# A change to a kernel

A Trainium2 kernel in Tile. Each change is traced through the code before it is run; then its result is given, and at the end why.

## The inputs

From the reference program:

~~~python
D_MODEL = 1024
BATCH = 1
SEQ = 256
DEPTH = 2
EPS = 1e-6
HG_HEADS = 4
HG_HEAD_DIM = 128
HG_DIM = HG_HEADS * HG_HEAD_DIM
GLA_HEADS = 4
GLA_DK = 64
GLA_DV = 128
GLA_KDIM = GLA_HEADS * GLA_DK
GLA_VDIM = GLA_HEADS * GLA_DV
GLA_RANK = 16
GLA_TAU = 16.0
LA_CHUNK = 64
NSA_HEADS = 8
NSA_KV_GROUPS = 2
NSA_REP = NSA_HEADS // NSA_KV_GROUPS
NSA_DH = 64
NSA_DIM = NSA_HEADS * NSA_DH
NSA_KV_DIM = NSA_KV_GROUPS * NSA_DH
CMP_STRIDE = 16
CMP_BLK = 2 * CMP_STRIDE
CMP_HID = 128
SLC_BLK = 64
N_SEL = 16
WIN = 512
Q_BLOCK = 128
ROPE_THETA = 500000.0
ROT_DIM = NSA_DH // 4
N_BRANCH = 3
FF_DIM = ((8 * D_MODEL // 3 + 255) // 256) * 256
IN_SPLITS = (HG_DIM, HG_DIM, HG_DIM, HG_DIM,
             GLA_KDIM, GLA_KDIM, GLA_VDIM, GLA_RANK, GLA_VDIM,
             NSA_DIM, NSA_KV_DIM, NSA_KV_DIM, NSA_KV_DIM, NSA_KV_DIM, NSA_KV_DIM, NSA_KV_DIM,
             3 * NSA_HEADS,
             N_BRANCH * D_MODEL)
IN_COLS = sum(IN_SPLITS)
GRID_W = 64
CTX_LEN = 256
def setup_inputs(seed=0):
    out = dict(first_inputs(seed))
    for name, value in second_inputs(seed + 1).items():
        if name != "x":
            out[name + "_2"] = value
    return out
def setup_inputs(seed=0):
    import zlib
    import numpy as np
    out = dict(_drawn_inputs(seed))
    spreads = {}
    factors = {'hg_lb': 3.184,
     'hg_norm_g': 4.668,
     'gla_norm_g': 4.327,
     'cmp_pos_k': 8.0,
     'ctx_2': 3.136,
     'norm1_g_2': 5.924,
     'norm2_g_2': 4.432,
     'pool_b_2': 7.49,
     'pool_ls_2': 7.775,
     'attn_qg_2': 8.0,
     'attn_kg_2': 8.0,
     'moe_brg_2': 8.0,
     'moe_bre_2': 8.0}
    for name, (base, spread) in spreads.items():
        noise = np.random.default_rng([zlib.crc32(name.encode()), seed]).standard_normal(out[name].shape)
        drawn = base * np.exp(spread * noise) if base else spread * noise
        out[name] = __import__('jax').numpy.asarray(drawn.astype(out[name].dtype))
    for name, factor in factors.items():
        out[name] = (out[name] * factor).astype(out[name].dtype)
    return out
~~~

## The kernel

This version passes the check below. Parts that the changes do not touch are left out, as marked.

~~~python
import numpy as np
import concourse.bass as bass
import concourse.tile as tile
from concourse import mybir
from concourse.masks import make_identity
F32 = mybir.dt.float32
F32R = mybir.dt.float32r
BF = mybir.dt.bfloat16
I32 = mybir.dt.int32
AF = mybir.ActivationFunctionType
ALU = mybir.AluOpType
AX = mybir.AxisListType
PSUM = bass.MemoryType.PSUM
T = 256
D = 1024
KT = 8
FF = 2816
NEG = -float(2.0 ** 100)
EPS = 1e-6
C1 = 0.7978845608028654
def _cols():
    o = {}
    s = 0
    for n, w in (("hq", 512), ("hf", 512), ("hi", 512), ("hog", 512), ("gq", 256), ("gk", 256), ("gv", 512),
                 ("glr", 16), ("gog", 512), ("nq", 512), ("nkc", 128), ("nvc", 128), ("nks", 128), ("nvs", 128),
                 ("nkw", 128), ("nvw", 128), ("ngate", 24), ("mgate", 3072)):
        o[n] = np.arange(s, s + w)
        s += w
    return o
def _order():
    c = _cols()
    cat = np.concatenate
    nq = c["nq"].reshape(2, 4, 64).transpose(1, 0, 2).reshape(-1)
    fm = cat([c["nks"], c["nkw"], c["nkc"], c["nvc"], nq, c["hq"], c["hf"], c["gk"], c["gq"]])
    mg = c["mgate"].reshape(3, 4, 256).transpose(1, 0, 2).reshape(-1)
    ng = c["ngate"].reshape(2, 4, 3).transpose(1, 0, 2).reshape(-1)
    return cat([fm, mg]), cat([c["nvs"], c["nvw"]]), [ng, c["glr"]], [c["hi"], c["hog"], c["gv"], c["gog"]]
def _blocks(w):
    k, m = w.shape[0] // 128, w.shape[1] // 128
    b = w.reshape(k, 128, m, 128).transpose(1, 2, 0, 3).reshape(128, m * k // 16, 2048)
    return b.transpose(1, 0, 2)
def _kt(w):
    k, n = w.shape
    return w.reshape(k // 128, 128, n).transpose(1, 0, 2)
def _vec(v):
    return v.reshape(-1, 128).T
VOFF = {}
def _pack(inp):
# ... lines 49 to 59 left out
    def gu(l):
        w = np.stack([g["w_ffn_gate"][l].reshape(D, 22, 128), g["w_ffn_up"][l].reshape(D, 22, 128)], 2)
        return _blocks(w.reshape(D, 2 * FF))
# ... lines 63 to 66 left out
    def c1(w):
        return w.reshape(16, 128, 128).transpose(1, 0, 2).reshape(128, -1)
# ... lines 69 to 73 left out
    def add(name, a):
        nonlocal off
        VOFF[name] = off
        vs.append(a)
        off += a.shape[1]
# ... lines 79 to 89 left out
    for l in range(2):
# ... lines 91 to 93 left out
        add(f"rb_{l}", np.tile(np.concatenate([g["moe_brg_2"][l], g["moe_bre_2"][l]])[None], (128, 1)))
# ... lines 95 to 98 left out
    for nm in ("q", "k"):
        v = g[f"attn_{nm}g_2"][0]
        add(nm + "g", np.stack([np.tile(v, 2), np.tile(v[perm], 2)], 1))
# ... lines 102 to 119 left out
def _consts():
# ... lines 121 to 128 left out
    R = np.zeros((128, 128), f)
# ... lines 130 to 148 left out
    c["cqk"] = np.stack([np.tile(cm[i * 128:i * 128 + 128], (1, 2)) for i in range(2)], 1).reshape(128, 64)
# ... lines 150 to 166 left out
    R = np.zeros((128, 128), f)
# ... lines 168 to 186 left out
    c["iota"] = np.tile(np.arange(64, dtype=f)[None], (128, 1))
    c["tok"] = p.astype(f)[:, None]
    c["us"] = (p[:, None] < p[None]).astype(f)
    c["pr"] = np.tile(np.concatenate([np.arange(4, 0, -1), np.arange(16, 0, -1)]).astype(f)[None], (128, 1))
    c["e1"] = np.tile(np.arange(16, dtype=f)[None], (128, 1))
# ... lines 192 to 196 left out
    def cat(ks):
        off = {}
        s = 0
        for k in ks:
            off[k] = (s, c[k].shape[1])
            s += c[k].shape[1]
        return np.ascontiguousarray(np.concatenate([c[k] for k in ks], 1).astype(f)), off
# ... lines 204 to 208 left out
class Prog:
    def __init__(self, tc, a, out, ctx, dbg=None):
        self.tc, self.nc, self.a, self.out, self.dbg, self.ctx = tc, tc.nc, a, out, dbg, ctx
        P = lambda name, bufs, **k: ctx.enter_context(tc.tile_pool(name=name, bufs=bufs, **k))
        self.const = P("const", 1)
        self.stg = P("stg", 3)
# ... lines 215 to 224 left out
        self.wx, self.nsp = None, 0
        self.setup()
    def pools(self, ctx):
        return lambda name, bufs, **k: ctx.enter_context(self.tc.tile_pool(name=name, bufs=bufs, **k))
    def pools1(self, ctx):
        P = self.pools(ctx)
# ... lines 231 to 242 left out
        self.zb = self.c1.tile([128, 128], BF, name="zb")
        nc.vector.memset(self.zb, 0.0)
        self.rst = self.c1.tile([128, 512], BF, name="rst")
# ... lines 246 to 248 left out
        for k, (s, w) in a["_off"]["mk"].items():
            t = self.t1()[:, :w]
            nc.gpsimd.dma_start(t, a["mk"][:, s:s + w])
            self.mb[k] = self.c1.tile([128, w], BF, name=k + "b")
            nc.vector.tensor_copy(self.mb[k], t)
        self.lb = self.c1.tile([128, 3, 4], F32, name="lbt")
# ... lines 255 to 259 left out
        self.kcz = self.c1.tile([128, 2, 32], F32, name="kcz")
        nc.gpsimd.memset(self.kcz, 0.0)
        self.vc = self.c1.tile([64, 2, 65], F32, name="vc")
# ... lines 263 to 265 left out
        self.VSW = self.c1.tile([128, 2, 4, 65], F32, name="vsw")
        nc.gpsimd.memset(self.VSW[:, :, :, 64:65], 1.0)
        self.NMr = self.c1.tile([128, 256], F32R, name="nmr")
# ... lines 269 to 271 left out
    def consts(self, k, pool):
        t = pool.tile([128, self.a[k].shape[1]], F32, name="cst_" + k)
        self.nc.gpsimd.dma_start(t, self.a[k])
        return {n: t[:, s:s + w] for n, (s, w) in self.a["_off"][k].items()}
    def t4(self, dt=F32):
        return self.a4.tile([128, 4, 256], dt, tag="a4", name="a4")
    def t2(self, dt=F32):
        return self.a2.tile([128, 2, 256], dt, tag="a2", name="a2")
    def t1(self, dt=F32):
        return self.a1.tile([128, 256], dt, tag="a1", name="a1")
    def mm(self):
        return self.pmm.tile([128, 2, 256], F32, tag="mm", name="mm")
    def mx(self):
        return self.pmx.tile([128, 512], F32, tag="mx", name="mx")
    def small(self, shape, tag, dt=F32, bufs=None):
        return self.sm.tile(shape, dt, tag=tag, name=tag, **({"bufs": bufs} if bufs else {}))
    def dump(self, name, ap):
        if self.dbg is not None and name in self.dbg:
            self.nc.sync.dma_start(self.dbg[name], ap)
    def setup(self):
        nc, a = self.nc, self.a
        vec = self.const.tile([128, a["vec"].shape[1]], F32, name="vec")
        nc.gpsimd.dma_start(vec, a["vec"])
        self.v = lambda name, i, n=1: vec[:, VOFF[name] + i:VOFF[name] + i + n]
        self.idf = self.const.tile([128, 128], F32, name="idf")
        make_identity(nc, self.idf)
        self.idr = self.const.tile([128, 128], F32R, name="idr")
        nc.vector.tensor_copy(self.idr, self.idf)
        self.idb = self.const.tile([128, 128], BF, name="idb")
        nc.vector.tensor_copy(self.idb, self.idf)
        self.one = self.const.tile([128, 8, 2], F32, name="one")
# ... lines 303 to 306 left out
        self.MV = self.const.tile([128, 2, 48, 2], F32, name="MV")
        self.sc = self.const.tile([128, 8, 32], F32, name="sc")
# ... lines 309 to 315 left out
        self.onb = self.const.tile([128, 128], BF, name="onb")
        nc.vector.memset(self.onb, 1.0)
        self.usb = self.const.tile([128, 128], BF, name="usb")
# ... lines 319 to 321 left out
    def load(self, src, n=2048):
        t = self.stg.tile([128, 2048], F32, tag="stg", name="stg")
        if self.gate:
            self.nc.gpsimd.tensor_copy(t[:, :1], self.gate.pop())
        self.nc.sync.dma_start(t[:, :n], src)
        return t
    def load2(self, src):
        t = self.st2.tile([128, 1024], F32, tag="st2", name="st2")
        self.nc.gpsimd.dma_start(t, src)
        return t
    def split(self, t, n=1024):
        nc = self.nc
        self.nsp += 1
        if self.wx and self.nsp % 3 == 0:
            hi, lo = (self.wx.tile([128, 1024], F32R, tag=t, name=t) for t in ("xhi", "xlo"))
        else:
            hi = self.whp.tile([128, 1024], F32R, tag="whi", name="whi")
            lo = self.wlp.tile([128, 1024], F32R, tag="wlo", name="wlo")
        nc.scalar.activation(hi[:, :n], t, AF.Copy)
        nc.vector.tensor_sub(lo[:, :n], t, hi[:, :n])
        return hi, lo
    def stream(self, src):
        st = {"c": None, "h": None}
        def get(i):
            c, h, b = i // 16, i // 8, i % 8
            if st["c"] != c:
                st["c"], st["t"] = c, self.load(src[c])
            if st["h"] != h:
                o = (h % 2) * 1024
                st["h"], st["w"] = h, self.split(st["t"][:, o:o + 1024])
            return tuple(z[:, b * 128:b * 128 + 128] for z in st["w"])
        return get
    def halves(self, src, n):
        if self.early:
            yield from self.early.pop(0)
            return
        t = self.load(src, 2 * n)
        for h in range(2):
            yield self.split(t[:, h * n:h * n + n], n)
    def prod(self, out, get, i0, xs, first=True, last=True):
        nc = self.nc
        n = len(xs)
        for k, (xh, xl) in enumerate(xs):
            hi, lo = get(i0 + k)
            nc.tensor.matmul(out, hi, xh, start=first and k == 0, stop=False)
            nc.tensor.matmul(out, hi, xl, start=False, stop=False)
            nc.tensor.matmul(out, lo, xh, start=False, stop=last and k == n - 1)
    def split_act(self, src, hi, lo, scale=1.0):
        nc = self.nc
        nc.scalar.activation(hi, src, AF.Copy, scale=scale)
        if isinstance(scale, float) and scale == 1.0:
            nc.vector.tensor_sub(lo, src, hi)
        else:
            nc.vector.scalar_tensor_tensor(lo, src, scale, hi, op0=ALU.mult, op1=ALU.subtract)
    def rsqrt(self, v):
        nc = self.nc
# ... lines 378 to 383 left out
        for i in range(3):
            nc.vector.tensor_mul(t, y, y)
            nc.vector.scalar_tensor_tensor(t, t, -0.5, v, op0=ALU.mult, op1=ALU.mult)
            nc.vector.scalar_tensor_tensor(v if i == 2 else y, t, 1.5, y, op0=ALU.add, op1=ALU.mult)
        return v
    def rms(self, x, n=1):
        nc = self.nc
        ps = self.mx()[:, :2 * n].rearrange("p (n i) -> p n i", n=n)
# ... lines 392 to 404 left out
    def spread(self, r):
        pb = self.mx()[:, :256]
        for i in range(2):
            self.nc.tensor.matmul(pb[:, i * 128:i * 128 + 128], r[:, i:i + 1].to_broadcast([128, 128]), self.idf,
                                  start=True, stop=True)
        return pb
    def norm(self, x):
        v = self.small([128, 2], "nv")
        self.nc.vector.tensor_scalar(v, self.rms(x)[:, 0], EPS, None, op0=ALU.add)
        return self.spread(self.rsqrt(v))
    def norm_h(self, x, gname):
        nc = self.nc
        hh = self.hp.tile([128, KT, 256], F32R, tag="hh", name="hh")
        hl = self.hp.tile([128, KT, 256], F32R, tag="hl", name="hl")
# ... lines 419 to 425 left out
        self.r = self.rp.tile([128, 256], F32, tag="rr", name="rr")
        nc.scalar.copy(self.r, self.spread(v[:, 0]))
        return [(hh[:, k], hl[:, k]) for k in range(KT)]
    def bc(self, m, n):
        return m.rearrange("p (o t) -> p o t", o=1).to_broadcast([m.shape[0], n, m.shape[1]])
    def pair(self, get, i, h):
        ps = self.mm()
        for j in range(2):
            self.prod(ps[:, j], get, 8 * i + 8 * j, h)
        self.fill()
        return ps
    def fill(self):
        next(self.todo, None)
    def rows(self, hs, h, W, wide):
        nc = self.nc
        ps = [self.mm().rearrange("p a b -> p (a b)")[:, :W] for i in range(2)]
        for hf, (hi, lo) in enumerate(hs):
# ... lines 443 to 452 left out
    def values(self, l, c, h, half):
        hs = (z for q in range(2) for z in self.halves(self.a["w_tm"][l, 2 * c + q], 1024))
        V = self.a4.tile([128, 2, 512], F32, tag="a4", name="V")
        for i, ps in enumerate(self.rows(hs, h, 512, 2)):
            self.nc.scalar.activation(V[:, i], ps, AF.Copy, scale=self.rt[:, half, i:i + 1])
        return V
    def gates(self, l, c, h):
        nc = self.nc
        hs = (z for q in range(2) for z in self.halves(self.a["w_tm"][l, 2 * c + q], 1024))
        G = self.a4.tile([128, 2, 512], F32, tag="a4", name="G")
        for i, ps in enumerate(self.rows(hs, h, 512, 2)):
            nc.scalar.activation(G[:, i], ps, AF.Tanh, scale=self.rt[:, 1, i:i + 1])
            nc.vector.scalar_tensor_tensor(G[:, i], G[:, i], 1.0, ps, op0=ALU.add, op1=ALU.mult)
        return G
    def mixer(self, l, x):
# ... lines 468 to 470 left out
        qk = self.q8.tile([128, 8, 256], F32, tag="q8", name="qk")
# ... lines 472 to 474 left out
        Q = self.t4()
# ... lines 476 to 482 left out
        XF = self.t4()
        for c in range(2):
            nc.vector.tensor_mul(XF[:, 2 * c:2 * c + 2], self.pair(fm, 12 + 2 * c, h), self.bc(self.r, 2))
        P = self.hgrn(l, Q, XF)
        ps = self.rows(self.halves(a["w_nv"][l], 1024), h, 256, 4)
# ... lines 488 to 490 left out
        hi, lo = self.split(self.load(a["w_sm"][l], KT * 48)[:, :KT * 48], KT * 48)
        ps = self.mm()[:48, 0]
        for k, (xh, xl) in enumerate(h):
# ... lines 494 to 497 left out
        gz = self.q8.tile([64, 256], F32, tag="gz", name="gz")
# ... lines 499 to 501 left out
        V = self.values(l, 0, h, 1)
        G = self.gates(l, 1, h)
# ... lines 504 to 508 left out
        P = self.gla(l, q, k, gz, att[1])
        V = self.values(l, 2, h, 0)
        G = self.gates(l, 3, h)
# ... lines 512 to 516 left out
        def gates(mp):
            for b in range(3):
                t = self.mg.tile([128, 2, 256], F32, tag="mg", name="mg")
                nc.vector.tensor_mul(t, self.pair(fm, 20 + 6 * mp + 2 * b, h), self.bc(self.r, 2))
                nc.scalar.activation(t, t, AF.Tanh, scale=0.5)
                gate[mp, b] = t
        def branch(mp):
# ... lines 524 to 533 left out
            m = self.a4.tile([128, 2, 2, 256], F32R, tag="a4", name="m")
# ... lines 535 to 548 left out
    def level(self, q, k, b, B, nt, scale=1.0):
        nc = self.nc
        H = B // 2
# ... lines 552 to 567 left out
    def cross(self, q, k, b, nt, scale=1.0):
        nc = self.nc
        e = self.t2()
        qe = e.rearrange("p a b -> p (a b)")[:, :nt * 128].rearrange("p (n b) -> p n b", b=128)
        nc.scalar.activation(qe, b[:, :nt, 128:], AF.Exp, scale=scale)
        nc.vector.tensor_mul(qe, qe, q[:, :nt, 128:])
        e = self.t2()
        ke = e.rearrange("p a b -> p (a b)")[:, :nt * 128].rearrange("p (n b) -> p n b", b=128)
        nc.vector.tensor_sub(ke, b[:, :nt, 127:128].to_broadcast([128, nt, 128]), b[:, :nt, :128])
        nc.scalar.activation(ke, ke, AF.Exp, scale=scale)
        nc.vector.tensor_mul(ke, ke, k[:, :nt, :128])
        return qe, ke
    def diag(self, q, k, b, B, nt, tile, scale=1.0):
# ... lines 581 to 583 left out
        X, E = tile(), tile()
# ... lines 585 to 588 left out
        nc.scalar.activation(E, X, AF.Exp, scale=scale)
        nc.scalar.activation(X, X, AF.Exp, scale=-scale)
# ... lines 591 to 593 left out
    def logsig(self, E):
        nc = self.nc
        nc.scalar.activation(E, E, AF.Exp, scale=-1.0)
        nc.scalar.activation(E, E, AF.Ln, bias=1.0)
    def hgrn(self, l, Q, X):
        nc = self.nc
        E = self.t4()
        LF = self.t4()
        K = self.t4()
        nc.scalar.activation(E, X, AF.Abs)
        nc.vector.tensor_scalar(LF, X, 0.0, None, op0=ALU.min)
# ... lines 605 to 623 left out
        P1 = self.mg.tile([128, 4, 128], F32, tag="mg", name="P1")
# ... lines 625 to 644 left out
        ps = self.mx().rearrange("p (h t) -> p h t", h=4)
# ... lines 646 to 649 left out
    def gla(self, l, q, k, gz, nf):
        nc, a = self.nc, self.a
        ps = self.mx().rearrange("p (j t) -> p j t", j=2)
        E = self.t2()
        LF = self.t2()
# ... lines 655 to 668 left out
        P1 = self.mg.tile([128, 4, 128], F32, tag="mg", name="P1")
        PP = P0.rearrange("p (j r) t -> p j r t", r=2)
# ... lines 671 to 684 left out
    def lin_out(self, l, P, V, G, gname):
# ... lines 686 to 712 left out
        for c in range(2):
            pt = self.mx().rearrange("p (h t) -> p h t", h=2)
            y = self.a4.tile([128, 2, 2, 256], F32R, tag="a4", name="y")
# ... lines 716 to 723 left out
    def nsa_keys(self, l, qk):
        nc, a = self.nc, self.a
        cw1 = []
        for i in range(4):
            w = self.a4.tile([128, 1024], F32, tag="a4", name="cw1")
# ... lines 729 to 768 left out
        xg, u = self.t1()[:, :128], self.t1()[:, :128]
# ... lines 770 to 774 left out
        nc.vector.scalar_tensor_tensor(xg, u, 1.0, xg, op0=ALU.add, op1=ALU.mult)
# ... lines 776 to 790 left out
        MX = self.small([128, 2, 8, 3], "mxt")
# ... lines 792 to 819 left out
    def nsa_rows(self, l, att, gz):
# ... lines 821 to 829 left out
        PC = [self.t2(), self.t2()]
# ... lines 831 to 838 left out
        Y = self.t4().rearrange("p a b -> p (a b)").rearrange("p (i g j d) -> p i g j d", i=2, g=2, j=4)
        for j in range(4):
            PT = {}
# ... lines 842 to 875 left out
        for c in range(2):
# ... lines 877 to 881 left out
            y = self.a4.tile([128, 2, 2, 256], F32R, tag="a4", name="y")
            self.split_act(ps, y[:, 0], y[:, 1])
            for k in range(2):
                ys.append((y[:, 0, k], y[:, 1, k]))
        return ys
    def ffn(self, l, x):
# ... lines 888 to 891 left out
        for m in range(22):
            if m % 2 == 0:
                t = self.a4.tile([128, 2, 2, 256], F32R, tag="a4", name="hid")
# ... lines 895 to 901 left out
            self.split_act(s, t[:, 0, m % 2], t[:, 1, m % 2], 0.5)
            hid.append((t[:, 0, m % 2], t[:, 1, m % 2]))
        dn = self.stream(a["w_dn"][l])
        for mp in range(4):
# ... lines 906 to 913 left out
    def pools_a(self, ctx):
        P = self.pools(ctx)
        self.ca = P("ca", 1)
        self.pmx = P("pmx2", 5, space=PSUM)
        self.pad = P("pad2", 3, space=PSUM)
        self.st2 = None
        self.a2 = P("a2b", 12)
        self.mg = P("mgb", 6)
    def pools_m(self, ctx):
        P = self.pools(ctx)
        self.pmm = P("pmm3", 3, space=PSUM)
        self.pmx = P("pmx3", 5, space=PSUM)
        self.wx = P("wx", 2)
        self.b8 = P("b8", 6)
        self.b4 = P("b4", 3)
        self.a2 = P("a2c", 3)
    def pools_b(self, ctx):
        P = self.pools(ctx)
        self.cb = P("cb", 1)
        self.b8 = P("b8b", 9)
        self.b4 = P("b4b", 5)
        self.pmm = P("pmm4", 2, space=PSUM)
        self.pmx = P("pmx4", 2, space=PSUM)
        self.pms = P("pms", 3, space=PSUM)
        self.pmo = P("pmo", 1, space=PSUM)
        self.a2 = P("a2d", 6)
        self.c.update(self.consts("c2", self.cb))
        self.on1 = self.cb.tile([128, 128], F32, name="on1")
        self.nc.vector.memset(self.on1, 1.0)
    def pools_n(self, ctx):
        P = self.pools(ctx)
        self.w2 = P("w2", 7)
        self.cb = P("cn", 1)
        self.b8 = P("b8n", 4)
        self.b4 = P("b4n", 2)
        self.a2 = P("a2n", 3)
        self.pmm = P("pmm5", 2, space=PSUM)
        self.pmx = P("pmx5", 2, space=PSUM)
        self.pmo = P("pmo5", 4, space=PSUM)
        self.on1 = self.cb.tile([128, 128], F32, name="on1")
        self.nc.vector.memset(self.on1, 1.0)
    def adaln(self, l, cs):
        nc, a = self.nc, self.a
        old = None
        for c in list(cs) + [None]:
            ps = self.pad.tile([128, 512], F32, tag="ad", name="ad")
            if c is not None:
                if self.st2 is None:
                    t = self.load(a["w_mod"][l, c])
                    ws = [t[:, :1024], t[:, 1024:]]
                else:
                    ws = [self.load2(a["w_mod"][l, c][:, hf * 1024:hf * 1024 + 1024]) for hf in range(2)]
                for hf in range(2):
                    w = ws[hf].rearrange("p (k n) -> p k n", k=4)
                    for k in range(4):
                        nc.tensor.matmul(ps[32 * k:32 * k + 32, :256], self.sc[:, hf * 4 + k], w[:, k], start=hf == 0,
                                         stop=hf == 1)
            if old is not None:
                o, S = old
# ... lines 973 to 977 left out
            if c is not None:
                S = self.as_.tile([128, 256], F32, tag="as", name="as")
# ... lines 980 to 982 left out
    def mv(self, l, which, seg):
        return self.MV[:, l, which * 8:which * 8 + 8, seg]
    def gain(self, l, gname, which, seg):
        G = self.small([128, 8], "gain")
        self.nc.vector.scalar_tensor_tensor(G, self.mv(l, which, seg), 1.0, self.v(gname, 0, 8), op0=ALU.add,
                                            op1=ALU.mult)
        return G
    def modulate(self, x, l, gname, which, seg, sink):
        nc = self.nc
        G = self.gain(l, gname, which + 1, seg)
        sh = self.mv(l, which, seg)
        r = self.norm(x)
        for kt in range(KT):
            t = self.t1()
            nc.vector.scalar_tensor_tensor(t, x[:, kt], G[:, kt:kt + 1], r, op0=ALU.mult, op1=ALU.mult)
            sink(kt, t, sh[:, kt:kt + 1])
    def ms(self):
        return self.pms.tile([128, 512], F32, tag="ms", name="ms")
    def e8(self, dt=F32):
        return self.b8.tile([128, 8, 256], dt, tag="b8", name="b8")
    def e4(self, shape, dt=F32):
        return self.b4.tile(shape, dt, tag="b4", name="b4")
    def pool(self, x, seg, r, G, src, fin=None):
        nc, a = self.nc, self.a
        A = self.small([128, 2, 8], "pA")
# ... lines 1008 to 1010 left out
        for g in range(4):
# ... lines 1012 to 1015 left out
            pa = self.mg.tile([128, 2, 272], F32, tag="mg", name="pa")
# ... lines 1017 to 1029 left out
            for lev in range(g + 1):
                nx = self.mg.tile([128, 2, 272], F32, tag="mg", name="nx")
# ... lines 1032 to 1052 left out
    def tokens(self, x, l, seg, per, sink):
        nc = self.nc
        G = self.gain(l, f"m2_{l}", 4, seg)
# ... lines 1056 to 1076 left out
        self.R[l, seg] = self.route(l, lg, seg, per)
        yield
    def context(self):
        nc = self.nc
        xc = self.q8.tile([128, KT, 256], F32, tag="q8", name="xc")
# ... lines 1082 to 1085 left out
        def src(g):
            w, iv = (self.t2().rearrange("p a b -> p (a b)") for _ in range(2))
            iv = iv[:, :256]
            nc.gpsimd.dma_start(w, self.a["pw"][g])
            nc.gpsimd.dma_start(iv, self.a["inv"][:, g * 256:g * 256 + 256])
            return w, iv
        yield from self.pool(xc, 1, r, self.gain(0, "m1_0", 1, 1), src)
        nc.gpsimd.dma_start(self.xcd, xc.rearrange("p k t -> p (k t)"))
        def sink(g, ps):
            hi, lo = self.t2(F32R), self.t2(F32R)
            self.split_act(ps, hi, lo)
            for w, z in enumerate((hi, lo)):
                nc.gpsimd.dma_start(self.tokd[w].rearrange("p (i n) -> p i n", i=2)[:, :, g * 256:g * 256 + 256], z)
        yield from self.tokens(xc, 0, 1, 128, sink)
    def latent(self, x):
        nc = self.nc
        w = self.ca.tile([128, 4, 512], F32, name="pw")
        iv = self.ca.tile([128, 4, 256], F32, name="inv")
# ... lines 1104 to 1106 left out
        r, r0, G = self.last_norm(x)
        yield from self.pool(x, 0, r, G, lambda g: (w[:, g], iv[:, g]), (self.v("fin", 0, 8), r0))
        def sink(g, ps):
            s = slice(g * 256, g * 256 + 256)
            self.split_act(ps, self.tok[0][0][:, :, s], self.tok[0][1][:, :, s])
        yield from self.tokens(x, 0, 0, 128, sink)
    def first(self, w, prio, tag):
        nc = self.nc
        n, m = w.shape[1], w.shape[2]
        mx = self.small([128, 2, 1], "f_" + tag + "m")
        oh = self.small([128, 2, 16], "f_" + tag + "o")[:, :, :m]
        m2 = self.small([128, 2, 1], "f_" + tag + "n")
        nc.vector.tensor_reduce(mx, w, axis=AX.X, op=ALU.max)
        nc.vector.tensor_tensor(oh, w, mx.to_broadcast([128, n, m]), op=ALU.is_equal)
        nc.vector.tensor_mul(oh, oh, self.bc(prio, n))
        nc.vector.tensor_reduce(m2, oh, axis=AX.X, op=ALU.max)
        nc.vector.tensor_tensor(oh, oh, m2.to_broadcast([128, n, m]), op=ALU.is_equal)
        return mx, oh
    def route(self, l, ps, seg, per):
        nc = self.nc
        S = self.small
# ... lines 1128 to 1137 left out
        of = S([128, 2, 4], "of")
# ... lines 1139 to 1147 left out
        W = S([128, 2, 2, 1], "W")
# ... lines 1149 to 1181 left out
    def gates_of(self, r):
        nc = self.nc
        g = self.small([128, 2, 16], "gate")
        tmp = self.small([128, 2, 16], "em2")
        nc.vector.tensor_mul(g, r["o"][0], r["W"][:, 0].to_broadcast([128, 2, 16]))
        nc.vector.tensor_mul(tmp, r["o"][1], r["W"][:, 1].to_broadcast([128, 2, 16]))
        nc.vector.tensor_add(g, g, tmp)
        return g
    def every_expert(self, l, tok, R):
        nc, a = self.nc, self.a
        n = len(R)
        hT = []
        for th, tl in tok:
            h = self.e8()
            for i in range(2):
                t = self.whp.tile([128, 1024], F32, tag="whi", name="tf")
                nc.vector.tensor_add(t, th[:, i], tl[:, i])
                for q in range(2):
                    ps = self.mx().rearrange("p (k t) -> p k t", k=4)
                    for k in range(4):
                        s = (4 * q + k) * 128
                        nc.tensor.transpose(ps[:, k], t[:, s:s + 128], self.idf)
                    nc.scalar.copy(h[:, 4 * q:4 * q + 4, i * 128:i * 128 + 128], ps)
            hT.append(h)
        gate = [self.gates_of(r) for r in R]
        Y = [self.e8().rearrange("p a b -> p (a b)").rearrange("p (i n) -> p i n", i=2) for _ in R]
        for y in Y:
            nc.gpsimd.memset(y, 0.0)
        for e in range(16):
            wg = [self.load(a["moe"][l, e, c]).rearrange("p (k n) -> p k n", k=4) for c in range(2)]
            wd = self.load(a["moe"][l, e, 2]).rearrange("p (k n) -> p k n", k=2)
            for t in range(2 * n):
                ts = slice((t % 2) * 128, (t % 2) * 128 + 128)
                ps = self.mm().rearrange("p a b -> p (a b)")
                for k in range(KT):
                    nc.tensor.matmul(ps, hT[t // 2][:, k, ts], wg[k // 4][:, k % 4], start=k == 0, stop=k == KT - 1)
                s = self.t1()
                nc.scalar.activation(s, ps[:, :256], AF.Tanh, scale=0.5)
                nc.vector.scalar_tensor_tensor(s, s, 1.0, ps[:, :256], op0=ALU.add, op1=ALU.mult)
                nc.vector.scalar_tensor_tensor(s, ps[:, 256:], gate[t // 2][:, t % 2, e:e + 1], s, op0=ALU.mult,
                                               op1=ALU.mult)
                pt = self.mx()[:, :256]
                for j in range(2):
                    nc.tensor.transpose(pt[:, j * 128:j * 128 + 128], s[:, j * 128:j * 128 + 128], self.idf)
                h = self.t1()
                nc.scalar.activation(h, pt, AF.Copy, scale=0.5)
                for q in range(2):
                    po = self.mx()
                    qs = slice(q * 512, q * 512 + 512)
                    for k in range(2):
                        nc.tensor.matmul(po, h[:, k * 128:k * 128 + 128], wd[:, k, qs], start=k == 0, stop=k == 1)
                    yv = Y[t // 2][:, t % 2, qs]
                    nc.vector.tensor_add(yv, yv, po)
        return Y
    def count(self, R):
        nc = self.nc
        ci = self.small([128, 1], "ci", I32)
        cn = self.small([128, 1], "cm")
        nc.vector.tensor_max(cn, R[0]["cn"], R[-1]["cn"])
        nc.vector.tensor_copy(ci, cn)
        return nc.values_load(ci[0:1, 0:1], min_val=0, max_val=512, skip_runtime_bounds_check_because="a count of tokens")
    def places(self, r, quad):
        io = self.c["iota"].rearrange("p (a b s) -> p a b s", a=1, b=1).to_broadcast([128, 2, 4, 64])
        d = self.a2.tile([128, 2, 4, 64], F32R, tag="a2", name="Dt")
        pm = r["pm"][:, :, 4 * quad:4 * quad + 4].rearrange("p t (e o) -> p t e o", o=1)
        self.nc.vector.tensor_tensor(d, io, pm.to_broadcast([128, 2, 4, 64]), op=ALU.is_equal)
        return d
    def experts0(self, R):
        nc = self.nc
        for quad in range(4):
            self.quad_all(0, quad, self.tok, [self.places(r, quad) for r in R])
        with self.tc.If(self.count(R) > 64):
            Y = self.every_expert(0, self.tok, R)
            for seg, r in enumerate(R):
                nc.gpsimd.memset(r["W"][:, 0], 1.0)
                nc.gpsimd.memset(r["W"][:, 1], 0.0)
                for i in range(2):
                    r0 = 2048 + (2 * seg + i) * 128
                    nc.sync.dma_start(self.eb[r0:r0 + 128, :], Y[seg][:, i])
                    tmp = self.small([128, 1], "tk")
                    nc.vector.tensor_scalar(tmp, self.c["tok"], float(r0), None, op0=ALU.add)
                    nc.vector.tensor_copy(r["si"][:, 0, i], tmp)
    def combine0(self, r, seg, x):
        nc = self.nc
        rows = []
        for i in range(2):
            g = self.b8.tile([128, 2, 1024], F32, tag="b8", name="rows")
            for k in range(2):
                nc.gpsimd.indirect_dma_start(out=g[:, k], out_offset=None, in_=self.eb[:, :],
                                             in_offset=bass.IndirectOffsetOnAxis(ap=r["si"][:, k, i, 0:1], axis=0))
            w = self.t1().rearrange("p (k t) -> p k t", k=2)
            for k in range(2):
                nc.vector.tensor_scalar(w[:, k], self.idf, r["W"][:, k, i], None, op0=ALU.mult)
            rows.append((g, w))
        if seg:
            self.gate = [g[:, 1, :1]] * 3
        for kp in range(4):
            ps = self.mx().rearrange("p (j t) -> p j t", j=2)
            for j in range(2):
                s = (2 * kp + j) * 128
                for i, (g, w) in enumerate(rows):
                    for k in range(2):
                        nc.tensor.matmul(ps[:, j, i * 128:i * 128 + 128], g[:, k, s:s + 128], w[:, k], start=k == 0,
# ... lines 1285 to 1289 left out
    def combine(self, l, r, i):
        nc = self.nc
        z = []
        for k in range(2):
            g = self.e4([128, 1024])
            nc.gpsimd.indirect_dma_start(out=g, out_offset=None, in_=self.eb[l][:, :],
                                         in_offset=bass.IndirectOffsetOnAxis(ap=r["si"][:, k, i, 0:1], axis=0))
            z.append(g)
        nc.vector.tensor_scalar(z[0], z[0], r["W"][:, 0, i], None, op0=ALU.mult)
        nc.vector.scalar_tensor_tensor(z[0], z[1], r["W"][:, 1, i], z[0], op0=ALU.mult, op1=ALU.add)
        return z[0]
    def quad_all(self, l, quad, tok, Dt):
        nc, a = self.nc, self.a
        X = [[self.b8.tile([128, 4, 4, 2, 64], F32R, tag="b8", name="xg") for w in range(2)] for hf in range(2)]
        for k in range(KT):
            for seg in range(2):
                ps = self.mm()
                for w in range(2):
                    for t in range(2):
                        nc.tensor.matmul(ps[:, w], tok[seg][w][:, t, k * 128:k * 128 + 128],
                                         Dt[seg][:, t].rearrange("p e s -> p (e s)"), start=t == 0, stop=t == 1)
                v = ps.rearrange("p w (e s) -> p w e s", e=4)
                nc.scalar.copy(X[k // 4][0][:, k % 4, :, seg], v[:, 0])
                nc.vector.tensor_copy(X[k // 4][1][:, k % 4, :, seg], v[:, 1])
        for el in range(4):
            e = 4 * quad + el
            ps = self.mm().rearrange("p a b -> p (a b)")
            for c in range(2):
                for hf, (hi, lo) in enumerate(self.halves(a["moe"][l, e, c], 1024)):
                    for kk in range(2):
                        k = c * 4 + hf * 2 + kk
                        xh, xl = (X[c][w][:, hf * 2 + kk, el].rearrange("p g s -> p (g s)") for w in range(2))
                        s = slice(kk * 512, kk * 512 + 512)
                        nc.tensor.matmul(ps, xh, hi[:, s], start=k == 0, stop=False)
                        nc.tensor.matmul(ps, xh, lo[:, s], start=False, stop=False)
                        nc.tensor.matmul(ps, xl, hi[:, s], start=False, stop=k == KT - 1)
            s = self.t1()
            nc.scalar.activation(s, ps[:, :256], AF.Tanh, scale=0.5)
            nc.vector.scalar_tensor_tensor(s, s, 1.0, ps[:, :256], op0=ALU.add, op1=ALU.mult)
            nc.vector.tensor_mul(s, ps[:, 256:], s)
            pt = self.mx()[:, :256]
            for j in range(2):
                nc.tensor.transpose(pt[:, j * 128:j * 128 + 128], s[:, j * 128:j * 128 + 128], self.idf)
            hh, hl = self.t1(F32R), self.t1(F32R)
            self.split_act(pt, hh, hl, 0.5)
            po = [self.mx() for q in range(2)]
            for k, (hi, lo) in enumerate(self.halves(a["moe"][l, e, 2], 1024)):
                ks = slice(k * 128, k * 128 + 128)
                for q in range(2):
                    qs = slice(q * 512, q * 512 + 512)
                    nc.tensor.matmul(po[q], hh[:, ks], hi[:, qs], start=k == 0, stop=False)
                    nc.tensor.matmul(po[q], hh[:, ks], lo[:, qs], start=False, stop=False)
                    nc.tensor.matmul(po[q], hl[:, ks], hi[:, qs], start=False, stop=k == 1)
            eo = self.e4([128, 1024])
            for q in range(2):
                nc.scalar.copy(eo[:, q * 512:q * 512 + 512], po[q])
            nc.gpsimd.dma_start(self.eb[e * 128:e * 128 + 128, :], eo)
    def quad_few(self, l, quad, tok, D, gate, g2r, y):
        nc, a = self.nc, self.a
        X = self.b8.tile([128, 8, 4, 64], F32, tag="b8", name="xg")
        for kp in range(4):
            ps = self.mm()
            for j in range(2):
                k = 2 * kp + j
                for i, (w, t) in enumerate(((0, 0), (0, 1), (1, 0), (1, 1))):
                    nc.tensor.matmul(ps[:, j], tok[w][:, t, k * 128:k * 128 + 128], D[:, t].rearrange("p e s -> p (e s)"),
                                     start=i == 0, stop=i == 3)
            nc.scalar.copy(X[:, 2 * kp:2 * kp + 2].rearrange("p k e s -> p k (e s)"), ps)
        for pr in range(2):
            e0 = 4 * quad + 2 * pr
# ... lines 1360 to 1366 left out
            ct = self.t1(F32R)
            nc.scalar.copy(ct, pt[:, :256])
            gc = self.small([128, 1], "tk")
            for i in range(2):
# ... lines 1371 to 1397 left out
            for q in range(2):
                eo = self.b4.tile([128, 512], F32, tag="eo", name="eo")
                eh, el = (self.b4.tile([128, 512], F32R, tag=t, name=t) for t in ("eh", "el"))
# ... lines 1401 to 1406 left out
    def chunk(self, src):
        n = self.nchunk = (getattr(self, "nchunk", -1) + 1) % 14
        if n >= 10:
            t = [p.tile([128, 1024], F32, tag=g, name="wq") for p, g in ((self.whp, "whi"), (self.wlp, "wlo"))]
# ... lines 1411 to 1415 left out
        else:
            t = self.w2.tile([128, 2048], F32, tag="w2", name="w2")
            self.nc.sync.dma_start(t, src)
        return [t[:, :1024], t[:, 1024:]]
    def attn(self, x, xc):
        nc, a = self.nc, self.a
        hs = []
        for seg, xx in enumerate((x, xc)):
            th, tl = self.e8(F32R), self.e8(F32R)
            def sink(kt, t, sh, th=th, tl=tl):
                nc.scalar.activation(th[:, kt], t, AF.Identity, bias=sh)
                nc.vector.scalar_tensor_tensor(tl[:, kt], t, sh, th[:, kt], op0=ALU.add, op1=ALU.subtract)
# ... lines 1428 to 1436 left out
        KA = self.b8.tile([128, 2, 2, 512], F32R, tag="b8", name="KA")
        KB = self.b8.tile([128, 2, 2, 512], F32R, tag="b8", name="KB")
# ... lines 1439 to 1444 left out
        def project(c):
            ps = self.pair(qkw, 2 * c + 2, hs[0])
            sq, q = self.t2(), self.t2()
            nc.scalar.activation(sq, ps, AF.Square)
            nc.scalar.copy(q, ps)
            return sq, q
        q0 = project(0)
        kk = self.e8()[:, :4].rearrange("p a b -> p (a b)").rearrange("p (m s t) -> p m s t", m=2, s=2)
# ... lines 1453 to 1464 left out
        KL = self.b4.tile([128, 2, 512], F32R, tag="b4", name="KL")
# ... lines 1466 to 1485 left out
        V = self.b4.tile([128, 4, 256], F32, tag="b4", name="va")
        wv = list(self.halves(a["wv"], 1024))
        for seg in range(2):
# ... lines 1489 to 1491 left out
        QQ = [self.b8.tile([128, 2, 2, 2, 256], F32R, tag="b8", name="QQ") for _ in range(2)]
# ... lines 1493 to 1497 left out
        def queries(c, sq, q):
            QA, QB = QQ[c % 2][:, 0], QQ[c % 2][:, 1]
# ... lines 1500 to 1519 left out
            MX = self.small([128, 2, 2, 2], "amx")
# ... lines 1521 to 1538 left out
        def heads(c):
            QA, QB = QQ[c % 2][:, 0], QQ[c % 2][:, 1]
            po = self.ms().rearrange("p (m t) -> p m t", m=2)
            su = self.pmo.tile([128, 256], F32, tag="su", name="su")
            for m in range(2):
                PT = [self.e4([128, 4, 256]) for g in range(2)]
# ... lines 1545 to 1569 left out
            O = self.e4([128, 2, 256])
# ... lines 1571 to 1586 left out
    def wide(self, out, r):
        for g in range(2):
            self.nc.tensor.matmul(out[64 * g:64 * g + 64], r[:, g:g + 1].to_broadcast([128, 64]), self.idf, start=True,
                                  stop=True)
    def headrms(self, ps, n):
        v = self.small([128, 16], "hv")[:, :n]
        self.nc.vector.tensor_scalar(v, ps.rearrange("p a b c -> p (a b c)"), EPS, None, op0=ALU.add)
        return self.rsqrt(v)
    def block2(self, x):
        from contextlib import ExitStack
        with ExitStack() as ctx:
            self.c2 = self.pools(ctx)("c2", 1)
            self.xc = self.c2.tile([128, KT, 256], F32, name="xc")
# ... lines 1600 to 1607 left out
    def layer0(self, x, xc, tp):
        from contextlib import ExitStack
        nc = self.nc
        self.tok = [[tp.tile([128, 2, 1024], F32R, name=f"tok{s}{w}") for w in range(2)] for s in range(2)]
        with ExitStack() as ca:
            self.pools_a(ca)
            nc.gpsimd.dma_start(xc.rearrange("p k t -> p (k t)"), self.xcd)
            for w in range(2):
                nc.gpsimd.dma_start(self.tok[1][w].rearrange("p i n -> p (i n)"), self.tokd[w])
            for _ in self.latent(x):
                self.fill()
            for _ in self.todo:
                pass
        with ExitStack() as cm:
            self.pools_m(cm)
            R = [self.R[0, 0], self.R[0, 1]]
            self.experts0(R)
            for seg, xx in enumerate((x, xc)):
                self.combine0(R[seg], seg, xx)
        self.wx = None
    def layer1(self, x):
        nc = self.nc
        g2r = self.cb.tile([128, 1024], F32, name="g2r")
        for q in range(2):
            ps = self.mm().rearrange("p a b -> p (a b)")
            for k in range(4):
                t = self.t1()[:, :128]
                nc.vector.tensor_scalar(t, self.idf, self.mv(1, 5, 0)[:, q * 4 + k:q * 4 + k + 1], None, op0=ALU.mult)
                nc.tensor.matmul(ps[:, k * 128:k * 128 + 128], self.on1, t, start=True, stop=True)
            nc.scalar.copy(g2r[:, q * 512:q * 512 + 512], ps)
        tok = [self.e8(F32R).rearrange("p a b -> p (a b)").rearrange("p (i n) -> p i n", i=2) for w in range(2)]
        def sink(g, ps):
            s = slice(g * 256, g * 256 + 256)
            self.split_act(ps, tok[0][:, :, s], tok[1][:, :, s])
        for _ in self.tokens(x, 1, 0, 64, sink):
            pass
        r = self.R[1, 0]
        gate = self.gates_of(r)
        def residual(ps, i, q, stop):
            for k in range(4):
                nc.tensor.matmul(ps[:, k * 128:k * 128 + 128], x[:, q * 4 + k, i * 128:i * 128 + 128], self.idf,
                                 start=k == 0, stop=stop and k == 3)
        y = [[self.pmo.tile([128, 512], F32, tag="y", name="y") for q in range(2)] for i in range(2)]
        for i in range(2):
            for q in range(2):
                residual(y[i][q], i, q, False)
        for quad in range(4):
            self.quad_few(1, quad, tok, self.places(r, quad), gate, g2r, y)
        o = [self.whp.tile([128, 1024], F32, tag="whi", name="o") for i in range(2)]
        for i in range(2):
            for q in range(2):
                (nc.scalar.copy if q else nc.vector.tensor_copy)(o[i][:, q * 512:q * 512 + 512], y[i][q])
        with self.tc.If(self.count([r]) > 64):
            Y, = self.every_expert(1, [tok], [r])
            for i in range(2):
                nc.vector.tensor_mul(Y[:, i], Y[:, i], g2r)
                for q in range(2):
# ... lines 1665 to 1668 left out
        for i in range(2):
            nc.sync.dma_start(self.out[i * 128:i * 128 + 128, :], o[i])
    def rows_behind(self):
        nc = self.nc
        z = self.t4().rearrange("p a b -> p (a b)")
        nc.gpsimd.memset(z, 0.0)
        self.eb = self.dr.tile([2560, 1024], F32, name="eb")
        for t in range(4):
            nc.gpsimd.dma_start(self.eb[2048 + t * 128:2176 + t * 128, :], z)
    def run(self):
        from contextlib import ExitStack
        nc = self.nc
        self.R = {}
        self.xcd = self.dr.tile([128, 2048], F32, name="xcd")
        self.tokd = [self.dr.tile([128, 2048], F32R, name=f"tokd{w}") for w in range(2)]
        x = self.xp.tile([128, KT, 256], F32, tag="x", name="x")
        with ExitStack() as c1:
            self.pools1(c1)
            nc.sync.dma_start(x, self.a["xT"].rearrange("p (k t) -> p k t", k=KT))
            for l, todo in enumerate((self.adaln(0, range(24)), self.adaln(1, range(12)))):
                self.todo = todo
                self.mixer(l, x)
# ... lines 1691 to 1702 left out
    def last_norm(self, x):
# ... lines 1704 to 1710 left out
        G = self.gain(0, "m1_0", 1, 0)
        nc.vector.tensor_mul(G, G, fin)
        r = self.spread(v[:, 1])
        r0 = self.t1()
        nc.scalar.copy(r0, self.spread(v[:, 0]))
        return r, r0, G
_OUT = (1, 256, 1024)
def kernel(**inputs):
# ... lines 1719 to 1726 left out
    a = {k: nc.dram_tensor(f"in_{k}", v.shape, mybir.dt.from_np(v.dtype), kind="ExternalInput").ap()
         for k, v in arrays.items()}
    a["_off"] = off
    out = nc.dram_tensor("out_0", (T, D), F32, kind="ExternalOutput").ap()
# ... lines 1731 to 1736 left out
~~~

## The check

Each version is built for the chip and then run in the instruction-level simulator with its race detector on. The run must end, and the outputs must be finite and agree with the reference within bounds. A version can fail by a data race, a semaphore race, a deadlock, NaN or inf, wrong values, a read of memory that it has not written, or a refusal by the build. The simulator fills memory that was never written with NaN and refuses most reads of bytes that still belong to an earlier tile. Tile gives a tile its slot at its first write; tiles of one tag take their slots in the order in which the code first writes them, while other ready work may be reordered; a deadlock over slots is found when the kernel is built.

## Change 1, to the kernel above

~~~diff
--- before.py
+++ after.py
@@ -338,7 +338,7 @@
             hi = self.whp.tile([128, 1024], F32R, tag="whi", name="whi")
             lo = self.wlp.tile([128, 1024], F32R, tag="wlo", name="wlo")
         nc.scalar.activation(hi[:, :n], t, AF.Copy)
-        nc.vector.tensor_sub(lo[:, :n], t, hi[:, :n])
+        (nc.gpsimd if self.wx and self.nsp % 6 == 0 else nc.vector).tensor_sub(lo[:, :n], t, hi[:, :n])
         return hi, lo
     def stream(self, src):
         st = {"c": None, "h": None}
@@ -924,7 +924,7 @@
         self.pmm = P("pmm3", 3, space=PSUM)
         self.pmx = P("pmx3", 5, space=PSUM)
         self.wx = P("wx", 2)
-        self.b8 = P("b8", 6)
+        self.b8 = P("b8", 3)
         self.b4 = P("b4", 3)
         self.a2 = P("a2c", 3)
     def pools_b(self, ctx):
@@ -1265,7 +1265,9 @@
         nc = self.nc
         rows = []
         for i in range(2):
-            g = self.b8.tile([128, 2, 1024], F32, tag="b8", name="rows")
+            if i == 0:
+                G = self.b8.tile([128, 2, 2, 1024], F32, tag="b8", name="rows")
+            g = G[:, i]
             for k in range(2):
                 nc.gpsimd.indirect_dma_start(out=g[:, k], out_offset=None, in_=self.eb[:, :],
                                              in_offset=bass.IndirectOffsetOnAxis(ap=r["si"][:, k, i, 0:1], axis=0))
@@ -1300,7 +1302,7 @@
         return z[0]
     def quad_all(self, l, quad, tok, Dt):
         nc, a = self.nc, self.a
-        X = [[self.b8.tile([128, 4, 4, 2, 64], F32R, tag="b8", name="xg") for w in range(2)] for hf in range(2)]
+        X = [self.b8.tile([128, 4, 4, 2, 2, 64], F32R, tag="b8", name="xg") for hf in range(2)]
         for k in range(KT):
             for seg in range(2):
                 ps = self.mm()
@@ -1308,9 +1310,8 @@
                     for t in range(2):
                         nc.tensor.matmul(ps[:, w], tok[seg][w][:, t, k * 128:k * 128 + 128],
                                          Dt[seg][:, t].rearrange("p e s -> p (e s)"), start=t == 0, stop=t == 1)
-                v = ps.rearrange("p w (e s) -> p w e s", e=4)
-                nc.scalar.copy(X[k // 4][0][:, k % 4, :, seg], v[:, 0])
-                nc.vector.tensor_copy(X[k // 4][1][:, k % 4, :, seg], v[:, 1])
+                (nc.vector.tensor_copy if k % 2 else nc.scalar.copy)(
+                    X[k // 4][:, k % 4, :, :, seg].rearrange("p e w s -> p w e s"), ps.rearrange("p w (e s) -> p w e s", e=4))
         for el in range(4):
             e = 4 * quad + el
             ps = self.mm().rearrange("p a b -> p (a b)")
@@ -1318,7 +1319,7 @@
                 for hf, (hi, lo) in enumerate(self.halves(a["moe"][l, e, c], 1024)):
                     for kk in range(2):
                         k = c * 4 + hf * 2 + kk
-                        xh, xl = (X[c][w][:, hf * 2 + kk, el].rearrange("p g s -> p (g s)") for w in range(2))
+                        xh, xl = (X[c][:, hf * 2 + kk, el, w].rearrange("p g s -> p (g s)") for w in range(2))
                         s = slice(kk * 512, kk * 512 + 512)
                         nc.tensor.matmul(ps, xh, hi[:, s], start=k == 0, stop=False)
                         nc.tensor.matmul(ps, xh, lo[:, s], start=False, stop=False)
~~~

### Trace

1. The diff, hunk by hunk.
 - `split`: the `lo` subtraction moves from VectorE to GpSimd when `self.wx` is set and `self.nsp % 6 == 0`. It touches `lo`, `hi` and the staging slice `t`.
 - `pools_m`: pool `b8` goes from 6 bufs to 3.
 - `combine0`: the two gather tiles `[128, 2, 1024]` become one `G` of `[128, 2, 2, 1024]`, with `g = G[:, i]`.
 - `quad_all` allocation: four `xg` tiles of `[128, 4, 4, 2, 64]` become two of `[128, 4, 4, 2, 2, 64]`, with dims k, e, w, seg, s.
 - `quad_all` copies: two evacuations per PSUM tile become one, on ScalarE for even k and VectorE for odd k.
 - `quad_all` reads: `xh, xl` index `X[c][:, hf * 2 + kk, el, w]`.

2. `split` on GpSimd. Is the operand legal, given that GpSimd cannot touch PSUM? In `halves` and `stream`, `t` comes from `self.load`, which returns a `stg` tile in SBUF. `hi` and `lo` come from `wx`, since a multiple of 6 is also a multiple of 3. So nsp = 3 uses `xhi`/`xlo` with VectorE, nsp = 6 uses them with GpSimd, and nsp = 1, 2, 4, 5 use `whi`/`wlo` with VectorE. All three operands are SBUF. The Trainium skill's GPSIMD page lists ordinary elementwise work there as legal but slower. The order `hi` written by ScalarE, then read by GpSimd, then `lo` read by TensorE, is a tile dependency and gets its semaphore. After layer 0, `self.wx = None` turns the branch off.

3. Can GpSimd's queue close a cycle with `nc.gpsimd.dma_start(self.eb[...], eo)`? The store of expert e follows its own splits in the code, and its matmuls need only earlier subtractions. A later subtraction needs an `xlo` slot that earlier matmuls release. The code order is itself a valid order here, so this place adds no cycle.

4. `quad_all` layout. A tile has 4·4·2·2·64 = 4096 elements, or 16 KiB. For k = 0, seg = 0 the destination `X[0][:, 0, :, :, 0]` is [p, e 4, w 2, s 64] with steps 256, 128, 1; after the rearrangement it is [p, w, e, s] with steps 128, 256, 1. The source `ps` is [p, w 2, e 4, s 64]. Shapes match. For k = 7, seg = 1 the destination is `X[1][:, 3, :, :, 1]`, on VectorE.
 The read `X[c][:, j, el, w]` is [p, seg 2, s 64], contiguous, merging to 128 columns as `(g s)`, the same column order as before. Every (k, e, w, seg) block is written before its expert loop: 8 k values × 2 segs × 8 (e, w) blocks. `ps` is 2 KiB, one bank, and one instruction reads it. Nothing is left unwritten.

5. `quad_all` slots. Two tiles per quad, three slots. Quad 0 uses slots 0 and 1; quad 1's first tile takes slot 2, and its second waits for quad 0's half 0, released by matmuls earlier in the code. Quad 3 behaves likewise. This use fits.

6. `combine0`. `G` holds 2·2·1024 floats, 16 KiB, one slot per segment. For i = 0 `G` is made; for i = 1 `g = G[:, 1]`, with `G` still bound. Each `g[:, k]` is written by its gather before the matmuls read `g[:, k, s:s + 128]`. `self.gate = [g[:, 1, :1]] * 3` still names i = 1, k = 1. Some lines of this function are left out; the printed ones are consistent.

7. Space for `b8`: 6 × 8 KiB = 48 KiB before, 3 × 16 KiB = 48 KiB after. No growth. But a tile of 8 KiB now occupies a whole slot, so which other code draws from this pool in `pools_m`? `e8` does: `return self.b8.tile([128, 8, 256], dt, tag="b8", name="b8")`, the same tag. `experts0` calls `self.every_expert(0, self.tok, R)` while `pools_m` is in force.

8. `every_expert` with n = 2. `self.tok` has two segments, so `for th, tl in tok: h = self.e8()` makes hT0 and hT1. Then `Y = [self.e8()... for _ in R]` makes Y0 and Y1. That is four `b8` tiles, against three slots. First writes in code order: hT0 by `nc.scalar.copy(h[...], ps)`, hT1 likewise, Y0 by `nc.gpsimd.memset(y, 0.0)`, then Y1 by its memset. Once the `xg` tiles are released, the first three fill the pool.

9. Could Y1 get a slot from an earlier release? hT0 is read by `nc.tensor.matmul(ps, hT[t // 2][:, k, ts], ...)` for t = 0, 1 in every e, last at e = 15. hT1 is read for t = 2, 3 to e = 15. Y0 is added to up to e = 15 and then stored to `eb` after the call. So the earliest possible release is hT0's, after e = 15, t = 1.

10. Can reordering run t = 0, 1 up to e = 15 without Y1? At e = 0, t = 2, the products `po` go to `mx` banks and leave only through `nc.vector.tensor_add(yv, yv, po)` into Y1, which waits for the memset. Pool `pmx3` has 5 banks. In e = 0, t = 2 strands 2 banks and t = 3 strands 2, leaving 1. With that one bank e = 1, t = 0 and 1 can still pass `pt` and each `po` through, adding to Y0. At e = 1, t = 2, `pt` passes, `po` for q = 0 takes the fifth bank and stays. The next `mx` tile has no bank, and slots of a tag are handed out in code order, so e = 2, t = 0 cannot overtake. The `stg` tiles also bind: e = 1's `wd` is still needed by the unfinished products.
 So e = 15 is never reached, hT0 is never released, and Y1's memset never gets a slot: a cycle.

11. Does `with self.tc.If(self.count(R) > 64)` hide this when no expert overflows? The body is emitted whatever the runtime count, and its tiles are allotted when the kernel is scheduled. The cycle is therefore present at build. Layer 1's call uses `pools_n`, `b8n` with 4 bufs and n = 1, two tiles, so it is not affected.

12. Weighing. The new layout, the wider copies, `G` and the GpSimd subtraction all close. The certain fault is the halved slot count against the four `e8` tiles that the layer-0 overflow path holds at once; it arises on every schedule and before any simulation. The forecast is a deadlock over slots of tag `b8`, found when the kernel is built.

Verdict before the run: it deadlocks (chance of passing: 3 in 100).

### Result

The version deadlocked.

~~~text
DeadlockException: Deadlock detected!
Tile b8_14869 (needed by I-14871, InstMemset from kernel.py::1209) is waiting for a slot of tag 'b8' (without tag= or offset=, a tile's tag is its name) of pool 'b8' (bufs=3); all of that tag's slots are held by b8_14800, b8_14829, b8_14868.
Tile mx_15062 (needed by I-15063, InstMatmult from kernel.py::1232) is waiting for a slot of tag 'mx' (without tag= or offset=, a tile's tag is its name) of pool 'pmx3' (bufs=5); all of that tag's slots are held by mx_14948, mx_14952, mx_14974, mx_14978, mx_15058.
Tile stg_15096 (needed by I-15097, InstDMACopy from kernel.py::326) is waiting for a slot of tag 'stg' (without tag= or offset=, a tile's tag is its name) of pool 'stg' (bufs=3); all of that tag's slots are held by stg_14986, stg_15092, stg_15094.
Tile mm_15176 (needed by I-15177, InstMatmult from kernel.py::1217) is waiting for a slot of tag 'mm' (without tag= or offset=, a tile's tag is its name) of pool 'pmm3' (bufs=3); all of that tag's slots are held by mm_15098, mm_15124, mm_15150.
If the tiles on a line above must be live at the same time, raise bufs= for their tag or give some of them another tag.
  line 1732, in kernel: with tile.TileContext(nc, schedule_with_timeline_sim=True) as tc:
~~~

## Trying a fix

Steps 7 to 10 found this fault. The message's b8_14869, awaited by the memset at line 1209, is Y1; its three holders are hT0, hT1 and Y0, and the mx, stg and mm lines follow from it. The call must fit three slots of 16 KiB.

~~~diff
--- before.py
+++ after.py
@@ -1192,6 +1192,7 @@
         n = len(R)
         hT = []
-        for th, tl in tok:
-            h = self.e8()
+        H = self.b8.tile([128, n, 8, 256], F32, tag="b8", name="b8")
+        for seg, (th, tl) in enumerate(tok):
+            h = H[:, seg]
             for i in range(2):
                 t = self.whp.tile([128, 1024], F32, tag="whi", name="tf")
@@ -1205,5 +1206,6 @@
             hT.append(h)
         gate = [self.gates_of(r) for r in R]
-        Y = [self.e8().rearrange("p a b -> p (a b)").rearrange("p (i n) -> p i n", i=2) for _ in R]
+        YY = self.b8.tile([128, n, 2, 1024], F32, tag="b8", name="b8")
+        Y = [YY[:, seg] for seg in range(n)]
         for y in Y:
             nc.gpsimd.memset(y, 0.0)
~~~

In layer 0 the call now holds two 16 KiB tiles against three slots, so Y1 shares the slot of Y0 and both memsets can run. Layer 1 has n = 1 and keeps two 8 KiB tiles. No pool grows. The remaining risk is what the deadlock hid: the GpSimd subtraction, the wide copies, and the larger G that self.gate keeps alive past the end of pools_m. Each looks sound on the printed lines, so a pass is likely. Chance of passing: 82 in 100.

The patched version passed the check.

The run confirms that two tiles in `every_expert` remove the deadlock, and that change 1's other hunks pass together with it; none was tested alone, and the patched version was not run on a chip. The result does not show whether the overflow branch was taken. The patch cures the fault and gives up only the separate release of each segment's tile. The forecast's `self.gate` outliving `pools_m` rests partly on left-out lines.

## Why change 1 failed

The message gives the rule: once all slots of a tag in a pool are held, the next tile of that tag gets its slot only when a holder is released. No order of the work helps when the holders' last uses depend on the waiting tile. Before the change `P("b8", 6)` protected these lines: the four tiles of `every_expert` fitted with two slots to spare.

On a chip. The build stops while the instructions are being ordered, so no program exists and nothing reaches a chip.

The trace in hindsight. Steps 8 to 10 decided it and hold, and the ids of the message bear out step 10's order: at 26 ids per t, plus 6 for an expert's loads, the fifth `mx` holder is the first half of t = 2 of expert 1, and the oldest `stg` holder is that expert's `wd`.

Step 11 counts the two tiles that the layer 1 call makes. The two `tok` tiles of the same tag are live beside them, so the total is four, exactly the bufs of `b8n`, and the step's conclusion stands.

The first result settles that the `tc.If` body counts at build. The patched version leaves the code of steps 2 to 6 alone, so its pass supports those steps taken together. The deciding lines were all printed.

To carry over. When a change lowers a pool's `bufs`, even at equal bytes, list every caller that draws from each tag while that pool is in force, rarely taken `If` bodies included, and count how many tiles of one tag must be live together, those made before the call included.
